# A change to a kernel

A Trainium2 kernel in Tile. Each change is traced through the code before it is run; then its result is given, and at the end why.

## The inputs

From the reference program:

~~~python
D_MODEL = 1024
BATCH = 1
SEQ = 512
DEPTH = 2
NUM_MIXERS = 4
RMS_EPS = 1e-6
ROPE_THETA = 500000.0
ATTN_BLOCK = 128
SSM_D_INNER = 2 * D_MODEL
SSM_HEAD_DIM = 64
SSM_N_HEADS = SSM_D_INNER // SSM_HEAD_DIM
SSM_D_STATE = 128
SSM_N_GROUPS = 8
SSM_CONV = 4
SSM_CHUNK = 128
SSM_BC_DIM = SSM_N_GROUPS * SSM_D_STATE
SSM_CONV_DIM = SSM_D_INNER + 2 * SSM_BC_DIM
SSM_IN_COLS = SSM_D_INNER + SSM_CONV_DIM + SSM_N_HEADS
SSM_DT_MIN = 0.001
SSM_DT_MAX = 0.1
MLA_N_HEADS = 16
MLA_Q_LORA = 3 * D_MODEL // 8
MLA_KV_LORA = D_MODEL // 4
MLA_NOPE_DIM = 128
MLA_ROPE_DIM = 64
MLA_V_DIM = 128
MLA_QK_DIM = MLA_NOPE_DIM + MLA_ROPE_DIM
MLA_WIDTH = MLA_N_HEADS * MLA_V_DIM
MLA_IN_COLS = MLA_Q_LORA + MLA_KV_LORA + MLA_ROPE_DIM + MLA_WIDTH
FOX_N_HEADS = 16
FOX_HEAD_DIM = 128
FOX_WIDTH = FOX_N_HEADS * FOX_HEAD_DIM
FOX_IN_COLS = 3 * FOX_WIDTH + FOX_N_HEADS + FOX_WIDTH
FOX_F_BIAS_MEAN = 3.0
DIL_CONFIGS = ((128, 1), (512, 4), (2048, 16))
DIL_N_HEADS = 8
~~~

The reference program's inputs, by name, type and shape:

~~~text
x: float32 [1, 512, 1024]
norm_w: float32 [2, 1024]
final_norm_w: float32 [1024]
ssm_in_w: float32 [1, 1024, 6176]
ssm_conv_w: float32 [1, 4, 4096]
ssm_conv_b: float32 [1, 4096]
ssm_dt_bias: float32 [1, 32]
ssm_A_log: float32 [1, 32]
ssm_D: float32 [1, 32]
ssm_norm_w: float32 [1, 2048]
ssm_out_w: float32 [1, 2048, 1024]
mla_in_w: float32 [1, 1024, 2752]
mla_q_norm_w: float32 [1, 384]
mla_kv_norm_w: float32 [1, 256]
mla_uq_w: float32 [1, 384, 3072]
mla_ukv_w: float32 [1, 256, 4096]
mla_out_w: float32 [1, 2048, 1024]
fox_in_w: float32 [0, 1024, 8208]
fox_f_bias: float32 [0, 16]
fox_out_w: float32 [0, 2048, 1024]
dil_in_w: float32 [0, 1024, 10240]
dil_out_w: float32 [0, 1024, 1024]
~~~

## The kernel

This version passes the check below. Parts that the changes do not touch are left out, as marked.

~~~python
import functools
import itertools
from contextlib import ExitStack
import numpy as np
import concourse.bass as bass
import concourse.tile as tile
from concourse import mybir
F32 = mybir.dt.float32
F32R = mybir.dt.float32r
AF = mybir.ActivationFunctionType
ALU = mybir.AluOpType
P = 128
T = 512
D = 1024
KD = D // P
NCH = T // P
EPS = 1e-6
NG = 8
NH = 32
MH = 16
QL, KVL = 384, 256
# ... lines 22 to 25 left out
K_N = 2048
U_IN, U_OUT0, U_M1, U_MZ, U_OUT1 = 0, 48, 64, 70, 86
S0P = (13.82, 14.2, 15.4, 15.6, 17.62)
SU = (0.64, 1.42)
P0 = (6.0, 6.8, 11.91, 15.25, 17.25, 24.88, 34.5)
P1 = (1.0, 2.4, 3.8, 12.0, 18.2)
# ... lines 32 to 46 stand in the diff
        self.st = net.st.pop(g)
        tri = lambda ap: ap.rearrange("p (c h) -> p c h", c=NCH)
        self.dt, self.dend, self.dtot = tri(net.dt[:]), tri(net.dend), tri(net.dtot)
        self.xw = self.wk.tile([P, 3, 4, 64], F32, tag="xw", name=net.nm("xw"), bufs=1)
        self.xdt = []
    def cb(self):
        nc, net, wk, v = self.nc, self.net, self.wk, self.nc.vector
        B, C = self.st["B"], self.st["C"]
        ch = lambda ap: ap.rearrange("p (c s) -> p c s", c=NCH)
        pb = net.ssd_aux()
        for c in range(3):
            s = slice(c * P, (c + 1) * P)
            nc.tensor.transpose(pb[:, s], B[:, s], net.ident)
        self.BT = wk.tile([P, 3 * P], F32, tag="BT", name=net.nm("BT"), bufs=1)
        nc.scalar.copy(self.BT[:], pb[:, :3 * P])
        pc = net.ssd_aux()
        for c in range(NCH):
# ... lines 64 to 66 left out
        v.tensor_tensor(ch(cb[:]), ch(pc[:]), net.triu[:, None, :].to_broadcast([P, NCH, P]), op=ALU.mult)
        for L in self.L:
            v.tensor_tensor(L[:], L[:], cb[:], op=ALU.mult)
    def x(self, j):
        nc, net, wk, v = self.nc, self.net, self.wk, self.nc.vector
        x = self.st[f"x{j}"]
        px = net.ssd_aux()
        for c in range(NCH):
# ... lines 75 to 77 left out
        xp = wk.tile([P, NCH, 2, 64], F32, tag="xdt", name=net.nm("xdt"), bufs=2)
        v.tensor_tensor(xp[:], px[:].rearrange("p (c h d) -> p c h d", c=NCH, h=2),
                        self.dt[:, :, h0:h0 + 2].unsqueeze(3).to_broadcast([P, NCH, 2, 64]), op=ALU.mult)
        v.tensor_tensor(self.xw[:, :, 2 * j:2 * j + 2, :], xp[:, :3],
                        self.dend[:, :3, h0:h0 + 2].unsqueeze(3).to_broadcast([P, 3, 2, 64]), op=ALU.mult)
        self.xdt.append(xp)
    def states(self):
        nc, net, wk, v = self.nc, self.net, self.wk, self.nc.vector
        ps = [net.ssd_aux(), net.ssd_aux()]
# ... lines 87 to 91 left out
        for c in range(3):
# ... lines 93 to 95 left out
            else:
                d = self.dtot[:, c, 4 * self.g:4 * self.g + 4].unsqueeze(2).to_broadcast([P, 4, 64])
                v.tensor_tensor(s[:], self.S[-1][:], d, op=ALU.mult)
                v.tensor_tensor(flat(s[:]), pp[c], flat(s[:]), op=ALU.add)
            self.S.append(s)
    def y(self):
        nc, net, wk, v, g = self.nc, self.net, self.wk, self.nc.vector, self.g
        C = self.st["C"]
        yds, yos, Es = [], [], []
        for j in range(2):
            E = wk.tile([P, T], F32, tag="E", name=net.nm("E"), bufs=2)
            h0 = 4 * g + 2 * j
            nc.sync.dma_start(E[:64, :], net.ea_d[h0:h0 + 1, :].to_broadcast([64, T]))
            nc.sync.dma_start(E[64:, :], net.ea_d[h0 + 1:h0 + 2, :].to_broadcast([64, T]))
            Es.append(E)
        for j in range(2):
            yo = net.ssd_aux()
            for c in range(1, NCH):
# ... lines 114 to 117 left out
        for j in range(2):
            yd = net.ps.tile([P, T], F32, tag="yd", name=net.nm("yd"), bufs=2)
            for c in range(NCH):
# ... lines 121 to 125 left out
        for j in range(2):
            E, yo, yd = Es[j], yos[j], yds[j]
            y = net.o16.tile([P, T], F32, tag="o", name=net.nm("y"))
            v.tensor_tensor(E[:, P:], yo[:, P:], E[:, P:], op=ALU.mult)
            d = net.cols[:, C_D + 2 * g + j:C_D + 2 * g + j + 1]
            v.scalar_tensor_tensor(y[:], self.st[f"x{j}"][:], d, yd[:], op0=ALU.mult, op1=ALU.add)
            v.tensor_tensor(y[:, P:], y[:, P:], E[:, P:], op=ALU.add)
            v.tensor_tensor(y[:], y[:], self.st[f"z{j}"][:], op=ALU.mult)
            self.ys.append(y)
class Net:
    def __init__(self, ctx, tc, t):
        self.ctx, self.tc, self.nc, self.t = ctx, tc, tc.nc, t
        self.n = 0
    def nm(self, s):
        self.n += 1
        return f"{s}_{self.n}"
    def build(self):
# ... lines 143 to 146 left out
        self.whi = pool("whi", 3)
        self.wlo = pool("wlo", 3)
        self.act = pool("act", 8)
        self.o16 = pool("o16", 16)
# ... lines 151 to 155 left out
        self.cols = const.tile([P, C_N], F32, name="cols")
        self.ident = const.tile([P, P], F32, name="ident")[:]
        self.rows = const.tile([P, 2 * NH], F32, name="rows")
        self.phase, self.group, self.before, self.head = "", [], [], None
        self.wqueue = nc.sync
        self.wq = []
# ... lines 162 to 167 stand in the diff
        for i in range(16):
            self.wq.append(("w", U_OUT0 + i))
        for i in range(6):
            self.wq.append(("w", U_M1 + i))
        self.wq += [("w", U_MZ + i) for i in range(3)] + [("ua", 0), ("w", U_MZ + 3), ("ub", 0), ("uc", 0), ("w", U_MZ + 4)]
        out = [("w", U_OUT1 + i) for i in range(16)]
        for h in range(14):
            j = h // 2 + 1
            self.wq += [("ua", j)] if h % 2 == 0 else [("ub", j), ("uc", j)]
            if h < 11:
                self.wq.append(("w", U_MZ + 5 + h))
            self.wq += [out.pop(0) for _ in range({11: 1, 12: 1, 13: 2}.get(h, 0))]
        self.wq += out
        with tc.tile_pool(name="ps_s", bufs=1, space=bass.MemoryType.PSUM) as ps, \
                tc.tile_pool(name="ssm", bufs=2) as wk:
            self.ps, self.wk = ps, wk
            self.ssm()
        with tc.tile_pool(name="ps_m", bufs=1, space=bass.MemoryType.PSUM, reuse_waits="tile") as ps, \
                tc.tile_pool(name="mla", bufs=2, reuse_waits="tile") as wk:
# ... lines 187 to 202 stand in the diff
        return i
    def S(self, out, in_, **k):
        if self.phase != "S":
            self.before = self.group
            self.phase, self.group = "S", []
        i = self.nc.scalar.activation(out, in_, AF.Silu, **k)
        self.link(i, self.before)
        self.group.append(i)
        return i
    def sched(self, feed, pieces=()):
        pieces = sorted(pieces, key=lambda p: p[0])
# ... lines 214 to 233 stand in the diff
        raw = self.wraw.tile([P, n], F32, tag="raw", name=self.nm("raw"))
        self.wqueue.dma_start(raw[:], self.t[kind][idx])
        return raw
    def split_weight(self, raw, cuts=()):
        nc = self.nc
        n = raw.shape[1]
        hi = self.whi.tile([P, n], F32R, tag="hi", name=self.nm("whi"))
# ... lines 241 to 247 stand in the diff
        return self.ps.tile([P, n], F32, tag="mm", name=self.nm("mm"), bufs=3)
    def passes(self, w, xh, xl, ks, base=0):
        hi, lo = w
        seq = []
        for k in range(ks):
            c = slice(base + k * P, base + (k + 1) * P)
            seq += [(hi[:, c], xh[k][:]), (hi[:, c], xl[k][:]), (lo[:, c], xh[k][:])]
        return seq
    def gemm(self, ps, w, xh, xl, ks, base=0):
        seq = self.passes(w, xh, xl, ks, base)
        for i, (a, b) in enumerate(seq):
            self.nc.tensor.matmul(ps, a, b, start=i == 0, stop=i == len(seq) - 1)
            if i % 6 == 5 and i < len(seq) - 1:
                yield 6 * 0.216
    def gemm2(self, ps, ws, xh, xl, ks):
        seqs = [self.passes(w, xh, xl, ks) for w in ws]
        for k in range(ks):
            for p, seq in zip(ps, seqs):
                for i in range(3 * k, 3 * k + 3):
                    self.nc.tensor.matmul(p, seq[i][0], seq[i][1], start=i == 0, stop=i == 3 * ks - 1)
# ... lines 268 to 274 stand in the diff
        lo = pool.tile([P, n], F32R, tag=tagp + "l", name=self.nm(tagp + "l"))
        nc.scalar.copy(hi[:], src)
        nc.vector.tensor_tensor(lo[:], src, hi[:].bitcast(F32), op=ALU.subtract)
        return hi, lo
    def rstd_of(self, pssum, n, pool=None, tags=("r0", "rt", "rr")):
# ... lines 280 to 283 left out
        self.E(r0[:], pssum, AF.Ln, scale=1.0 / n)
        self.E(r0[:], r0[:], AF.Exp, scale=-0.5)
        nc.vector.scalar_tensor_tensor(t[:], pssum, -0.5 / n, r0[:], op0=ALU.mult, op1=ALU.mult)
        nc.vector.tensor_tensor(t[:], t[:], r0[:], op=ALU.mult)
        nc.vector.scalar_tensor_tensor(r[:], t[:], 1.5, r0[:], op0=ALU.add, op1=ALU.mult)
        return r
    def eps_of(self, n):
        nc = self.nc
        if n not in self.epst:
            e = self.const.tile([P, 1], F32, name=f"eps{n}")
            nc.vector.memset(e[:], EPS * n / P)
# ... lines 295 to 297 left out
    def sumsq(self, tiles, n, pstag, pool=None, tags=("r0", "rt", "rr"), after=None):
        nc = self.nc
        acc = None
        for x in tiles:
# ... lines 302 to 305 left out
            if acc is None:
                acc = self.nrm.tile([P, T], F32, tag="sqa", name=self.nm("sqa"))
                nc.vector.tensor_scalar(acc[:], sq[:], self.eps_of(n), None, op0=ALU.add)
            else:
                nc.vector.tensor_tensor(acc[:], acc[:], sq[:], op=ALU.add)
        pool = pool or self.nrm
        hi = pool.tile([P, T], F32R, tag=tags[0], name=self.nm("sqh"))
        lo = pool.tile([P, T], F32R, tag=tags[1], name=self.nm("sql"))
        nc.scalar.copy(hi[:], acc[:])
        nc.vector.tensor_tensor(lo[:], acc[:], hi[:].bitcast(F32), op=ALU.subtract)
        ps = self.ps.tile([P, T], F32, tag=pstag, name=self.nm("pssq"), bufs=self.bufs[pstag])
        nc.tensor.matmul(ps[:], self.onesr[:], hi[:], start=True, stop=False)
        nc.tensor.matmul(ps[:], self.onesr[:], lo[:], start=False, stop=True)
        return ps[:]
    def ssm(self):
        tc, nc, t, wk = self.tc, self.nc, self.t, self.wk
        self.epst = {}
        self.st = {}
        self.bufs = {"aux": 3, "yd": 2, "mm": 3}
# ... lines 325 to 330 left out
        self.phase, self.group = "E", [self.head]
        raws = [self.wraw.tile([P, D], F32, tag="raw", name=self.nm("raw")) for _ in range(2)]
        self.wload = 2
        for k in range(KD):
# ... lines 335 to 337 left out
            if k % 2 == 0:
                s = slice(k * P, (k + 2) * P)
                for i, raw in enumerate(raws):
                    nc.sync.dma_start(raw[:, s], t["w"][i, :, s])
# ... lines 342 to 352 left out
        ws = [self.split_weight(raw, (256, 512, 768)) for raw in raws]
        for k in range(KD):
            a = self.o16.tile([P, T], F32R, tag="o", name=self.nm("vh"))
            b = self.o16.tile([P, T], F32R, tag="o", name=self.nm("vl"))
            last = nc.scalar.activation(a[:], self.xs[k][:], AF.Copy, scale=nw[:, k:k + 1])
            if k % 2 == 0:
                for w in ws:
                    next(w)
            nc.vector.scalar_tensor_tensor(b[:], self.xs[k][:], nw[:, k:k + 1], a[:].bitcast(F32), op0=ALU.mult,
                                           op1=ALU.subtract)
# ... lines 363 to 369 stand in the diff
        def norm0():
            pss = self.sumsq([x[:] for x in self.xs], D, "aux", after=last)
            box.append(self.rstd_of(pss, D))
        dt = self.ssm_dt(wdt, aux, vh, vl, lambda: box[0])
        step = lambda: next(dt, None)
        self.sched(self.ssm_in(0, None, None, (vh, vl, lambda: box[0] if box else None, 6)),
                   list(zip(S0P, (step, norm0, step, self.flush, step))))
        r = box[0]
        uh, ul = [], []
        def scaled():
            k = len(uh)
            u = wk.tile([P, T], F32, tag="u", name=self.nm("u"), bufs=3)
            nc.vector.scalar_tensor_tensor(u[:], self.xs[k][:], col(C_NW0 + k), r[:], op0=ALU.mult, op1=ALU.mult)
            a, b = self.split(u[:], "a", self.act)
# ... lines 384 to 387 left out
        for g in range(NG):
            ys, q = [], []
            pieces = [] if g == 0 else [(GN, late)]
            if g == 0:
                begin = lambda: q.append(SSD(self, 0, self.lexp(0), ys))
                pieces += [(SU[0] + SU[1] * k, scaled) for k in range(KD)]
                pieces += [(P0[0], step), (P0[1], step), (P0[1] + 0.1, begin)]
                at = P0[2:]
            else:
                q.append(SSD(self, g, self.lexp(g), ys))
                at = P1
            pieces += [(at[0], lambda: q[0].cb()), (at[1], lambda: q[0].x(0)), (at[2], lambda: q[0].x(1)),
                       (at[3], lambda: q[0].states()), (at[4], lambda: q[0].y())]
            if g + 1 < NG:
                mid = (vh, vl, lambda: r, MID) if g == 0 else (uh, ul, None, 0)
                self.sched(self.ssm_in(g + 1, uh, ul, mid), pieces)
                self.silus(g + 1)
                late = functools.partial(lambda g, ys: gn.extend(self.gnorm(g, ys)), g, ys)
            else:
                self.part = []
                pieces.append((G7, lambda: gn.extend(self.gnorm(g, ys))))
                self.sched(self.out_half(gn, 0, U_OUT0, [t["x"][k] for k in range(KD)]), pieces)
        self.run(self.out_half(gn, 1, U_OUT0, None))
        self.h = self.part
    def out_half(self, o, half, base, resid):
        nc = self.nc
        hs, ls = [], []
        for k in range(8):
            a, b = self.split(o[8 * half + k][:], "a", self.act)
            hs.append(a)
            ls.append(b)
        def add(m, ps):
            if half == 0:
# ... lines 421 to 424 left out
            nc.vector.tensor_tensor(r[:], ps[:], r[:], op=ALU.add)
        for m in range(KD - 2):
            w = self.weight("w", base + 8 * half + m)
            ps = self.mm()
            yield from self.gemm(ps[:], w, hs, ls, 8)
            add(m, ps)
            yield 6 * 0.216
        ws = [self.weight("w", base + 8 * half + m) for m in (KD - 2, KD - 1)]
        ps = [self.mm(), self.mm()]
        yield from self.gemm2([p[:] for p in ps], ws, hs, ls, 8)
        for i in range(2):
            add(KD - 2 + i, ps[i])
    def ssm_dt(self, wdt, aux, vh, vl, r):
        nc, wk, t = self.nc, self.wk, self.t
        w4 = wk.tile([P, KD, 4, NH], F32R, name="w4", bufs=1)
        for i in (0, 2):
            nc.scalar.copy(w4[:, :, i, :], wdt[:])
            nc.vector.tensor_tensor(w4[:, :, i + 1, :], wdt[:], w4[:, :, i, :].bitcast(F32), op=ALU.subtract)
        ps = aux()
# ... lines 444 to 450 left out
        nc.vector.tensor_tensor(d0[:], ps[:], r()[:], op=ALU.mult)
        yield
        pt = aux()
        for c in range(NCH):
            nc.tensor.transpose(pt[:, c * P:(c + 1) * P], d0[:, c * P:(c + 1) * P], self.ident)
        d1 = wk.tile([P, NCH, 4, NH], F32, name="d1", tag="u", bufs=3)
        nc.scalar.copy(d1[:].rearrange("p c a h -> p (c a h)"), pt[:])
        v = nc.vector
        sh = [P, NCH, NH]
        z = small("dz")
        z3 = z[:].rearrange("p (c h) -> p c h", c=NCH)
        v.tensor_tensor(z3, d1[:, :, 0, :], d1[:, :, 1, :], op=ALU.add)
        v.tensor_tensor(z3, z3, self.rows[:, None, 0:NH].to_broadcast(sh), op=ALU.add)
# ... lines 464 to 468 left out
        self.E(e[:], e[:], AF.Exp, scale=-1.0)
        v.tensor_scalar(y[:], e[:], 2.0, None, op0=ALU.add)
        v.reciprocal(y[:], y[:])
        v.tensor_tensor(y[:], y[:], e[:], op=ALU.mult)
        v.tensor_tensor(e[:], y[:], y[:], op=ALU.mult)
        v.tensor_scalar(q[:], e[:], 2.0 / 15, None, op0=ALU.mult)
        for n in (13, 11, 9, 7, 5, 3):
            v.scalar_tensor_tensor(q[:], q[:], 2.0 / n, e[:], op0=ALU.add, op1=ALU.mult)
        v.scalar_tensor_tensor(q[:], q[:], 2.0, y[:], op0=ALU.add, op1=ALU.mult)
        v.scalar_tensor_tensor(dt[:], z[:], 0.0, q[:], op0=ALU.max, op1=ALU.add)
        self.dt = dt
        nea = small("nea", NH)
        self.E(nea[:], self.rows[:, NH:2 * NH], AF.Exp)
        a4 = wk.tile([P, NCH, 4, NH], F32, name="a4", tag="u", bufs=3)
        v.scalar_tensor_tensor(a4[:, :, 0, :], dt[:].rearrange("p (c h) -> p c h", c=NCH), -1.0,
                               nea[:, None, :].to_broadcast(sh), op0=ALU.mult, op1=ALU.mult)
        v.tensor_copy(a4[:, :, 1:, :], a4[:, :, 0:1, :].to_broadcast([P, NCH, 3, NH]))
        a = small("da")
        v.tensor_copy(a[:].rearrange("p (c h) -> p c h", c=NCH), a4[:, :, 0, :])
        yield
        pa = aux()
        for c in range(NCH):
# ... lines 491 to 494 left out
        nc.scalar.copy(acT[:], pa[:])
        self.E(eac[:], acT[:], AF.Exp)
# ... lines 497 to 502 left out
        for c in range(NCH):
            nc.tensor.transpose(pq[:, c * P:(c + 1) * P], acT[:, c * P:(c + 1) * P], self.ident)
        self.ac = small("ac")
        v.tensor_copy(self.ac[:].rearrange("p (c h) -> p c h", c=NCH),
                      pq[:].rearrange("p (c a h) -> p c a h", c=NCH, a=4)[:, :, 0, :])
        pd = aux()
        nc.tensor.matmul(pd[:, 0:P], self.slow, a[:], start=True, stop=True)
        nc.tensor.matmul(pd[:, P:2 * P], self.ones, a[:], start=True, stop=True)
        de = small("dec", 2 * P)
        self.E(de[:], pd[:, :2 * P], AF.Exp)
        self.dend = de[:, :P]
        self.dtot = de[:, P:]
    def ssm_in(self, g, uh, ul, early):
        nc, wk = self.nc, self.wk
        col = lambda i: self.cols[:, i:i + 1]
        out, wait = {}, self.wait
        for i, (name, ct) in enumerate((("B", 16 + g), ("C", 24 + g), ("x0", 2 * g), ("x1", 2 * g + 1),
# ... lines 520 to 535 left out
            wait.append(functools.partial(self.ssm_evac, g, i, name, ct, ps, r, out))
# ... lines 537 to 540 left out
        self.st[g] = out
    def flush(self, n=8):
        while self.wait and n:
            self.wait.pop(0)()
            n -= 1
    def ssm_evac(self, g, i, name, ct, ps, r, out):
        nc, wk = self.nc, self.wk
# ... lines 548 to 550 left out
        src = ps
        if r is not None:
            src = o if i >= 4 else wk.tile([P, T], F32, tag="u", name=self.nm("raw"), bufs=3)
            nc.vector.tensor_tensor(src[:], ps[:], r()[:], op=ALU.mult)
        if i < 4:
            nc.scalar.activation(o[:], src[:], AF.Identity, bias=col(C_CB + ct), scale=col(C_CW + 4 * ct + 3))
            for d in (1, 2, 3):
                nc.vector.scalar_tensor_tensor(o[:, d:], src[:, :T - d], col(C_CW + 4 * ct + 3 - d),
                                               o[:, d:], op0=ALU.mult, op1=ALU.add)
        elif r is None:
            nc.scalar.copy(o[:], ps[:])
    def silus(self, g):
        for n in ("B", "C", "x0", "x1", "z0", "z1"):
            o = self.st[g][n]
            self.S(o[:], o[:])
    def lexp(self, g):
        nc, wk, v = self.nc, self.wk, self.nc.vector
        ac3 = self.ac[:].rearrange("p (c h) -> p c h", c=NCH)
        Ls = []
        for h in range(4):
            hh = 4 * g + h
            L = wk.tile([P, T], F32, tag="L", name=self.nm("L"), bufs=4)
            nc.sync.dma_start(L[:], self.ac_d[hh:hh + 1, :].to_broadcast([P, T]))
            on_act = h < LA[g > 1]
            for c in range(NCH):
                s = slice(c * P, (c + 1) * P)
                if on_act:
                    nc.scalar.activation(L[:, s], L[:, s], AF.Relu, bias=ac3[:, c, hh:hh + 1], scale=-1.0)
                else:
                    v.tensor_scalar(L[:, s], L[:, s], ac3[:, c, hh:hh + 1], 0.0, op0=ALU.subtract, op1=ALU.min)
            self.E(L[:], L[:], AF.Exp, scale=-1.0 if on_act else 1.0)
            Ls.append(L)
        return Ls
    def gnorm(self, g, ys):
        pss = self.sumsq([y[:] for y in ys], 256, "aux")
        r = self.rstd_of(pss, 256)
        for j, y in enumerate(ys):
            self.nc.vector.scalar_tensor_tensor(y[:], y[:], self.cols[:, C_SNW + 2 * g + j:C_SNW + 2 * g + j + 1], r[:],
                                                op0=ALU.mult, op1=ALU.mult)
        return ys
    def bank(self, name):
        return self.ps.tile([P, T], F32, tag="b", name=self.nm(name), bufs=8)
    def mla(self):
        tc, nc, t, wk = self.tc, self.nc, self.t, self.wk
        v = nc.vector
        self.bufs = {"b": 8}
# ... lines 597 to 601 left out
        hd = self.dram.tile([NCH, P, D], F32, name="hd")
        turned = hd[:].rearrange("c (j a) d -> a (c j) d", a=32)
        vh, vl = [], []
        for k in range(KD):
            h = self.h[k]
            a = self.act.tile([P, T], F32R, tag="ah", name=self.nm("vh"))
            b = self.act.tile([P, T], F32R, tag="al", name=self.nm("vl"))
            nc.scalar.activation(a[:], h[:], AF.Copy, scale=col(C_NW1 + k))
            v.scalar_tensor_tensor(b[:], h[:], col(C_NW1 + k), a[:].bitcast(F32), op0=ALU.mult, op1=ALU.subtract)
            vh.append(a)
            vl.append(b)
        cq = []
        pend = []
        for i in range(6):
            w = self.weight("w", U_M1 + i)
            ps = self.bank("mm")
            self.run(self.gemm(ps[:], w, vh, vl, KD))
# ... lines 619 to 621 left out
            if i >= 2:
                for k in (2 * i - 4, 2 * i - 3):
                    ht = wk.tile([P, T], F32, tag="ph", name=self.nm("ht"))
                    v.transpose(ht[:], self.h[k][:])
                    for b in range(4):
                        m = slice(32 * b, 32 * b + 32)
                        nc.sync.dma_start(turned[:, :, k * P + 32 * b:k * P + 32 * b + 32],
                                          ht[m, :].rearrange("a (j b) -> a j b", b=32))
            pend.append(ps)
            while pend and i >= NU:
# ... lines 632 to 649 stand in the diff
            yield from self.gemm(ps[:], w, vh, vl, KD)
            z = self.o16.tile([P, T], F32, tag="o", name=self.nm("z"))
            v.tensor_tensor(z[:], ps[:], r1[:], op=ALU.mult)
            zt.append(z)
            yield 8 * 0.216
# ... lines 655 to 665 stand in the diff
            ps = self.bank("mm")
# ... lines 667 to 699 stand in the diff
            for half in range(2):
                ps = self.bank("mm")
                for c2 in range(2):
                    c = 2 * half + c2
                    s = slice(c * P, (c + 1) * P)
                    seq = []
                    for k in range(2):
                        wc = slice(k * 256, k * 256 + 256)
                        seq += [(kh[k][:, s], wh[:, wc]), (kh[k][:, s], wl[:, wc]), (kl[k][:, s], wh[:, wc])]
                    for i, (a, b) in enumerate(seq):
                        nc.tensor.matmul(ps[:, c2 * 256:(c2 + 1) * 256], a, b, start=i == 0, stop=i == 5)
# ... lines 711 to 722 stand in the diff
            s = slice(b * P, (b + 1) * P)
            ps = self.bank("s")
            if b:
                seq = [(qa, kk[:, 0]), (qa, kk[:, 1]), (qb, kk[:, 0]), (r, k1), (r, k2)]
                for k, (x, y) in enumerate(seq):
# ... lines 728 to 732 left out
                nc.tensor.matmul(both, r[:, s], k12[:, :, :P], start=False, stop=True)
            p = self.res.tile([P, n], F32, tag="res", name=self.nm("p"))
            st = wk.tile([P, 4], F32, tag="st", name=self.nm("st"), bufs=8)
            mask = self.mask[:, T - n:]
            if b == 0:
# ... lines 738 to 756 stand in the diff
                    g = ("sqa", "r0", "rt", "sq")[kb]
                    pl = self.nrm.tile([P, T], F32R, tag=g, name=self.nm("pl"), bufs=SQ if g == "sq" else 1)
                else:
                    pl = wk.tile([P, n], F32R, tag=f"pl{kb}", name=self.nm("pl"), bufs=1)
                pl = pl[:, :n]
                nc.sync.dma_start(pl.bitcast(F32), pd[h % 2][kb * P:(kb + 1) * P, kb * P:])
                back[h, kb] = pl
        def turn(h, kb):
            n = T - kb * P
# ... lines 766 to 779 stand in the diff
            for k, (x, y) in enumerate(seq):
                nc.tensor.matmul(po[:, kb * P:], x, y, start=kb == 0 and k == 0, stop=kb == NCH - 1 and k == 2)
            if kb == NCH - 1:
                v.tensor_tensor(zt[h][:], po[:], zt[h][:], op=ALU.mult)
        def chain(*gs):
            for g in gs:
                yield from g
        self.hh = []
        def out0():
            yield from self.out_tok(zt, 0, hd)
        def norm(tiles, n, cw):
            at = (wk, ("qh", "ql", "s2"))
            pss = self.sumsq([x[:] for x in tiles], n, "b", *at)
            r = self.rstd_of(pss, n, *at)
            hs, ls = [], []
            for i, x in enumerate(tiles):
                v.scalar_tensor_tensor(x[:], x[:], col(cw + i), r[:], op0=ALU.mult, op1=ALU.mult)
                a = wk.tile([P, T], F32R, tag="ch", name=self.nm("ch"), bufs=5)
                b = wk.tile([P, T], F32R, tag="cl", name=self.nm("cl"), bufs=5)
                nc.scalar.copy(a[:], x[:])
                v.tensor_tensor(b[:], x[:], a[:].bitcast(F32), op=ALU.subtract)
                hs.append(a)
                ls.append(b)
            return hs, ls
        def steps(h):
            return [functools.partial(score, h, b) for b in range(NCH)] + [functools.partial(fetch, h)]
        outg = out0()
        self.run(zgemm(0))
        qh, ql = norm(cq[:3], QL, C_QW)
# ... lines 809 to 815 stand in the diff
        nc.scalar.copy(k1[lo, :], kr[lo, :])
        nc.scalar.copy(k2[hi, :], kr[hi, :])
        v.tensor_tensor(k2[lo, :], kr[lo, :], k1[lo, :].bitcast(F32), op=ALU.subtract)
        v.tensor_tensor(k1[hi, :], kr[hi, :], k2[hi, :].bitcast(F32), op=ALU.subtract)
        fa = front_a(0)
        self.run(itertools.islice(fa, 4))
# ... lines 822 to 879 stand in the diff
            r = self.hh[c][n]
            v.tensor_tensor(r[:, a:b], ps[:, a:b], r[:, a:b], op=ALU.add)
            if half == 0:
                return
            st = ss[c]
            sq = self.nrm.tile([P, T], F32, tag="sq", name=self.nm("sqt"), bufs=SQ)
# ... lines 886 to 892 stand in the diff
                x, sm = st[:, m:m + 1], st[:, 1:2]
                self.E(st[:, 4:5], x, AF.Ln, bias=sm)
                self.E(st[:, 5:6], st[:, 4:5], AF.Exp, scale=-0.5)
                v.tensor_scalar(st[:, 6:7], x, sm, -0.5, op0=ALU.add, op1=ALU.mult)
            v.tensor_tensor(r[:, a:b], r[:, a:b], self.fw[n][:, a:b], op=ALU.mult)
            if n == 1 and b == T:
                v.scalar_tensor_tensor(st[:, 7:8], st[:, 5:6], st[:, 6:7], st[:, 5:6], op0=ALU.mult, op1=ALU.mult)
                v.scalar_tensor_tensor(st[:, 8:9], st[:, 7:8], 1.5, st[:, 5:6], op0=ALU.add, op1=ALU.mult)
                r0, r1 = self.hh[c]
                nc.scalar.activation(r0[:], r0[:], AF.Copy, scale=st[:, 8:9])
                nc.sync.dma_start(t["out"][c, :, 0:T], r0[:])
                v.tensor_scalar(r1[:], r1[:], st[:, 8:9], None, op0=ALU.mult)
                nc.scalar.dma_start(t["out"][c, :, T:D], r1[:])
        for n in range(2):
            last = half == 1 and n == 1
            cuts = [(c, 0, T) for c in range(NCH)]
            if last:
                cuts[-1:] = [(NCH - 1, 0, T // 2), (NCH - 1, T // 2, T)]
            ps = [self.bank("ot") for _ in cuts]
# ... lines 912 to 924 stand in the diff
                    step(q, c, w2, n, (4, 5), False, False, a, b)
                    step(q, c, w3, n, (6, 7), False, True, a, b)
                    done(q, c, n, a, b)
                    yield 2.6
def hybrid_ssd_mla_kernel(tc, t):
    with ExitStack() as ctx, tc.manual_schedule(engines={mybir.EngineType.PE}):
# ... lines 931 to 945 left out
def _layout(x, norm_w, final_norm_w, ssm_in_w, ssm_conv_w, ssm_conv_b, ssm_dt_bias, ssm_A_log, ssm_D,
            ssm_norm_w, ssm_out_w, mla_in_w, mla_q_norm_w, mla_kv_norm_w, mla_uq_w, mla_ukv_w, mla_out_w, **_):
# ... lines 948 to 957 left out
    rope = mi[:, 640:704]
    m1 = tiles(np.concatenate([mi[:, :640], rope, rope], 1))
# ... lines 960 to 982 left out
def kernel(**inputs):
# ... lines 984 to 990 left out
    t["out"] = nc.dram_tensor("out_0_dram", (NCH, P, D), F32, kind="ExternalOutput").ap()
# ... lines 992 to 995 left out
~~~

## The check

Each version is built for the chip and then run in the instruction-level simulator with its race detector on. The run must end, and the outputs must be finite and agree with the reference within bounds. A version can fail by a data race, a semaphore race, a deadlock, NaN or inf, wrong values, a read of memory that it has not written, or a refusal by the build. The simulator fills memory that was never written with NaN and refuses most reads of bytes that still belong to an earlier tile. Tile gives a tile its slot at its first write; tiles of one tag take their slots in the order in which the code first writes them, while other ready work may be reordered; a deadlock over slots is found when the kernel is built.

## Change 1, to the kernel above

~~~diff
--- before.py
+++ after.py
@@ -32,15 +32,24 @@
 GN = 16.84
 G7 = 33.0
 SF = (0.6, 1.0, 2.0, 3.2, 8.0)
-SC = (0.0, 0.1, 0.18, 0.28, 0.5)
-TU = (0.02, 0.08, 0.38, 0.55)
-PR = (0.4, 0.56, 0.72, 0.94)
+SC = (0.0, 0.1, 0.18, 0.28, 0.55)
+TU = (0.12, 0.22, 0.46, 0.66)
+PR = (0.28, 0.4, 0.66, 0.94)
+VB = 4.4
+ZS = 0.44
 KO = (3, 4, 5, 8, 10)
 MID = 4
 NU = 1
 LA = (3, 1)
-OA = 8
+OA = 2
 SQ = 2
+class Later:
+    def __init__(self, fn, lag):
+        self.fn, self.lag, self.done = fn, lag, False
+    def now(self):
+        if not self.done:
+            self.done = True
+            self.fn()
 class SSD:
     def __init__(self, net, g, L, ys):
         self.net, self.nc, self.wk, self.g, self.L, self.ys = net, net.nc, net.wk, g, L, ys
@@ -162,6 +171,7 @@
         self.wpos = self.wload = 0
         self.wraws = []
         self.wready = {}
+        self.later, self.wlater, self.cuts = [], [], {}
         for g in range(NG):
             for i in range(6):
                 self.wq.append(("w", U_IN + 6 * g + i))
@@ -187,16 +197,32 @@
             self.ps, self.wk = ps, wk
             with tc.manual_schedule(engines={mybir.EngineType.SP}):
                 self.mla()
-    LOOK = 1
+    lagging = False
+    def defer(self, fn, lag=1):
+        e = Later(fn, lag)
+        if self.lagging:
+            self.later.append(e)
+        else:
+            e.now()
+        return e
+    def tick(self):
+        for e in list(self.later):
+            e.lag -= 1
+            if e.lag <= 0:
+                e.now()
+        self.later = [e for e in self.later if not e.done]
+    look = 1
     def link(self, ins, others):
-        for o in others:
+        for o in () if self.lagging else others:
             self.tc.add_manual_dep(ins.ins, o.ins.name, mybir.DependencyInfo(
                 mybir.DependencyClass.NoSync, mybir.DependencyReason.DATA), reason="table order")
-    def E(self, out, in_, func, **k):
+    def table(self):
         if self.phase != "E":
             pre = self.nc.scalar.preload_act_table_set("natural_log_exp_and_others")
             self.link(pre, self.group)
             self.phase, self.group, self.head = "E", [pre], pre
+    def E(self, out, in_, func, **k):
+        self.table()
         i = self.nc.scalar.activation(out, in_, func, **k)
         self.link(i, [self.head])
         self.group.append(i)
@@ -214,20 +240,26 @@
         done = 0.0
         for cost in feed:
             done += cost
+            self.tick()
             while pieces and pieces[0][0] <= done:
                 pieces.pop(0)[1]()
         for _, fn in pieces:
             fn()
     def weight(self, kind, idx):
         key = (kind, idx)
-        self.prefetch(self.wq.index(key) + 1 + self.LOOK)
-        return self.wready.pop(key)
+        self.prefetch(self.wq.index(key) + 1 + self.look)
+        w, e = self.wready.pop(key)
+        e.now()
+        return w
     def prefetch(self, want):
+        while self.wlater:
+            self.wlater.pop(0).now()
         while self.wload < min(want + 1, len(self.wq)):
             self.wraws.append(self.load_weight(*self.wq[self.wload]))
             self.wload += 1
         while self.wpos < min(want, len(self.wq)):
-            self.wready[self.wq[self.wpos]] = list(self.split_weight(self.wraws.pop(0)))[-1]
+            w = list(self.split_weight(self.wraws.pop(0)))[-1]
+            self.wready[self.wq[self.wpos]] = w, self.wlater[-1]
             self.wpos += 1
     def load_weight(self, kind, idx):
         n = {"w": 1024, "ua": 1024, "ub": 640, "uc": 512}[kind]
@@ -241,7 +273,8 @@
         lo = self.wlo.tile([P, n], F32R, tag="lo", name=self.nm("wlo"))
         for a, b in zip((0, *cuts), (*cuts, n)):
             nc.scalar.copy(hi[:, a:b], raw[:, a:b])
-            nc.vector.tensor_tensor(lo[:, a:b], raw[:, a:b], hi[:, a:b].bitcast(F32), op=ALU.subtract)
+            self.wlater.append(self.defer(functools.partial(
+                nc.vector.tensor_tensor, lo[:, a:b], raw[:, a:b], hi[:, a:b].bitcast(F32), op=ALU.subtract)))
             yield
         yield hi, lo
     def mm(self, n=T):
@@ -268,7 +301,7 @@
             yield 6 * 0.216
     def run(self, g):
         for _ in g:
-            pass
+            self.tick()
     def split(self, src, tagp, pool, n=T, tag=None):
         nc = self.nc
         hi = pool.tile([P, n], F32R, tag=tagp + "h", name=self.nm(tagp + "h"))
@@ -363,7 +396,7 @@
             vh.append(a)
             vl.append(b)
         for i, w in enumerate(ws):
-            self.wready[self.wq[i]] = next(w)
+            self.wready[self.wq[i]] = next(w), self.wlater[-1]
         self.wpos = 2
         self.ssd_aux = aux
         box, self.wait = [], []
@@ -632,18 +665,24 @@
                 o = self.o16.tile([P, T], F32, tag="o", name=self.nm("cq"))
                 v.tensor_tensor(o[:], pend.pop(0)[:], r1[:], op=ALU.mult)
                 cq.append(o)
-        def rope(raw):
+        def swap(raw):
             sw = wk.tile([P, T], F32, tag="rsw", name=self.nm("rsw"), bufs=1)
             for i in range(4):
                 j = i ^ 1
                 nc.gpsimd.dma_start(sw[32 * i:32 * i + 32, :], raw[32 * j:32 * j + 32, :])
+            return sw
+        def rope(raw, sw):
             v.tensor_tensor(raw[:], raw[:], self.cosT, op=ALU.mult)
             v.tensor_tensor(sw[:], sw[:], self.sinT, op=ALU.mult)
             v.tensor_tensor(raw[:], raw[:], sw[:], op=ALU.add)
             return raw
         lo, hi = slice(0, 64), slice(64, 128)
         zt = []
-        F = [{} for _ in range(8)]
+        F = [{"w": []} for _ in range(8)]
+        def settle(f):
+            for e in f["w"]:
+                e.now()
+            f["w"] = []
         def zgemm(i):
             w = self.weight("w", U_MZ + i)
             ps = self.bank("mm")
@@ -655,11 +694,19 @@
         def zsilu(m):
             for i in range(4 * m, 4 * m + 4):
                 self.S(zt[i][:], zt[i][:])
+            if m:
+                self.table()
         def ksplit(src):
             k = wk.tile([P, 2, T], F32R, tag="k", name=self.nm("k"))
             nc.scalar.copy(k[:, 0], src)
-            v.tensor_tensor(k[:, 1], src, k[:, 0].bitcast(F32), op=ALU.subtract)
-            return k
+            return k, self.defer(functools.partial(
+                v.tensor_tensor, k[:, 1], src, k[:, 0].bitcast(F32), op=ALU.subtract))
+        def qsplit(src):
+            a = wk.tile([P, T], F32R, tag="qh", name=self.nm("qh"))
+            b = wk.tile([P, T], F32R, tag="ql", name=self.nm("ql"))
+            nc.scalar.copy(a[:], src)
+            return (a, b), self.defer(functools.partial(
+                v.tensor_tensor, b[:], src, a[:].bitcast(F32), op=ALU.subtract))
         def front_a(j):
             f = F[j]
             w = self.weight("ua", j)
@@ -667,33 +714,43 @@
             yield from self.gemm(ps[:], w, qh, ql, 3)
             raw = wk.tile([P, T], F32, tag="rraw", name=self.nm("rraw"), bufs=1)
             nc.scalar.copy(raw[:], ps[:])
-            rot = rope(raw)
-            s1 = wk.tile([P, T], F32R, tag="s1", name=self.nm("s1"), bufs=1)
-            s2 = wk.tile([P, T], F32R, tag="s2", name=self.nm("s2"), bufs=2)
-            nc.scalar.copy(s1[lo, :], rot[lo, :])
-            nc.scalar.copy(s2[hi, :], rot[hi, :])
-            v.tensor_tensor(s1[hi, :], rot[lo, :], s1[lo, :].bitcast(F32), op=ALU.subtract)
-            v.tensor_tensor(s2[lo, :], rot[hi, :], s2[hi, :].bitcast(F32), op=ALU.subtract)
-            f["r", 0], f["r", 1] = s1, s2
+            sw = swap(raw)
             yield 0.2
             ps = self.bank("mm")
             yield from self.gemm(ps[:], w, qh, ql, 3, 384)
-            f["q", 0] = self.split(ps[:], "q", wk)
+            f["q", 0], e = qsplit(ps[:])
+            f["w"].append(e)
             yield 0.2
             ps = self.bank("mm")
             yield from self.gemm(ps[:], w, kh, kl, 2, 768)
-            f["k", 0] = ksplit(ps[:])
+            f["k", 0], e = ksplit(ps[:])
+            f["w"].append(e)
+            rot = rope(raw, sw)
+            s1 = wk.tile([P, T], F32R, tag="s1", name=self.nm("s1"), bufs=1)
+            s2 = wk.tile([P, T], F32R, tag="s2", name=self.nm("s2"), bufs=2)
+            f["r", 0], f["r", 1] = s1, s2
+            def casts():
+                nc.scalar.copy(s1[lo, :], rot[lo, :])
+                nc.scalar.copy(s2[hi, :], rot[hi, :])
+            def rests():
+                ea.now()
+                v.tensor_tensor(s1[hi, :], rot[lo, :], s1[lo, :].bitcast(F32), op=ALU.subtract)
+                v.tensor_tensor(s2[lo, :], rot[hi, :], s2[hi, :].bitcast(F32), op=ALU.subtract)
+            ea = self.defer(casts, 1)
+            f["w"].append(self.defer(rests, 2))
             yield 1.3
         def front_b(j):
             f = F[j]
             w = self.weight("ub", j)
             ps = self.bank("mm")
             yield from self.gemm(ps[:], w, qh, ql, 3)
-            f["q", 1] = self.split(ps[:], "q", wk)
+            f["q", 1], e = qsplit(ps[:])
+            f["w"].append(e)
             yield 0.2
             ps = self.bank("mm")
             yield from self.gemm(ps[:], w, kh, kl, 2, 384)
-            f["k", 1] = ksplit(ps[:])
+            f["k", 1], e = ksplit(ps[:])
+            f["w"].append(e)
             yield 1.3
             wh, wl = self.weight("uc", j)
             f["v"] = []
@@ -711,12 +768,14 @@
                 va = wk.tile([P, T], F32R, tag="va", name=self.nm("va"), bufs=3)
                 vb = wk.tile([P, T], F32R, tag="vb", name=self.nm("vb"), bufs=3)
                 nc.scalar.copy(va[:], ps[:])
-                v.tensor_tensor(vb[:], ps[:], va[:].bitcast(F32), op=ALU.subtract)
+                f["w"].append(self.defer(functools.partial(
+                    v.tensor_tensor, vb[:], ps[:], va[:].bitcast(F32), op=ALU.subtract)))
                 f["v"].append((va, vb))
                 yield 1.3
         pd = [self.dram.tile([T, T], F32, name=f"pd{i}") for i in range(2)]
         def score(h, b):
             f, i = F[h // 2], h % 2
+            settle(f)
             (qa, qb), kk = f["q", i], f["k", i]
             r = f["r", i]
             n = P * (b + 1)
@@ -738,19 +797,26 @@
                 v.tensor_tensor(p[:], ps[:, P:2 * P], mask, op=ALU.add)
                 mask = p[:]
             v.tensor_tensor_reduce(p[:], ps[:, :n], mask, -SCALE, 3.0e38, ALU.add, ALU.min, st[:, 0:1])
-            self.E(p[:], p[:], AF.Exp, scale=-1.0, bias=st[:, 0:1], accum_out=st[:, 1:2])
-            v.reciprocal(st[:, 2:3], st[:, 1:2])
-            v.tensor_scalar(p[:], p[:], st[:, 2:3], None, op0=ALU.mult)
-            pb = wk.tile([P, T], F32, tag="pb", name=self.nm("pb"))
-            v.transpose(pb[:, :n], p[:])
-            turned = pd[h % 2][:].rearrange("(j a) q -> a j q", a=32)
-            for i in range(4):
-                q = b * P + 32 * i
-                nc.sync.dma_start(turned[:, :n // 32, q:q + 32],
-                                  pb[32 * i:32 * i + 32, :n].rearrange("a (j q) -> a j q", q=32))
+            p_exp = self.defer(functools.partial(
+                self.E, p[:], p[:], AF.Exp, scale=-1.0, bias=st[:, 0:1], accum_out=st[:, 1:2]))
+            def finish():
+                p_exp.now()
+                v.reciprocal(st[:, 2:3], st[:, 1:2])
+                v.tensor_scalar(p[:], p[:], st[:, 2:3], None, op0=ALU.mult)
+                pb = wk.tile([P, T], F32, tag="pb", name=self.nm("pb"))
+                v.transpose(pb[:, :n], p[:])
+                turned = pd[h % 2][:].rearrange("(j a) q -> a j q", a=32)
+                for i in range(4):
+                    q = b * P + 32 * i
+                    nc.sync.dma_start(turned[:, :n // 32, q:q + 32],
+                                      pb[32 * i:32 * i + 32, :n].rearrange("a (j q) -> a j q", q=32))
+            ends.append(self.defer(finish, 2))
+        ends = []
         parts, acc = [[] for _ in range(MH)], {}
         back = {}
         def fetch(h):
+            while ends:
+                ends.pop(0).now()
             for kb in range(NCH):
                 n = T - kb * P
                 if h % 2:
@@ -766,14 +832,17 @@
             pl = back[h, kb]
             ph = wk.tile([P, T], F32R, tag="ph", name=self.nm("ph"))
             nc.scalar.copy(ph[:, :n], pl.bitcast(F32))
-            v.tensor_tensor(pl, pl.bitcast(F32), ph[:, :n].bitcast(F32), op=ALU.subtract)
-            parts[h].append((ph, pl))
+            e = self.defer(functools.partial(
+                v.tensor_tensor, pl, pl.bitcast(F32), ph[:, :n].bitcast(F32), op=ALU.subtract))
+            parts[h].append((ph, pl, e))
         def product(h, kb):
             f, i, n = F[h // 2], h % 2, T - kb * P
             if kb == 0:
                 acc[h] = self.bank("po")
             po = acc[h]
-            ph, pl = parts[h][kb]
+            settle(f)
+            ph, pl, e = parts[h][kb]
+            e.now()
             va, vb = f["v"][kb // 2]
             s = slice((kb % 2) * 256 + i * P, (kb % 2) * 256 + (i + 1) * P)
             seq = [(va[:, s], ph[:, :n]), (vb[:, s], ph[:, :n]), (va[:, s], pl[:, :n])]
@@ -809,7 +878,7 @@
         self.run(zgemm(1))
         kh, kl = norm(cq[3:5], KVL, C_KW)
         self.run(zgemm(2))
-        kr = rope(cq[5])
+        kr = rope(cq[5], swap(cq[5]))
         k12 = wk.tile([P, 2, T], F32R, name="k12", bufs=1)
         k1, k2 = k12[:, 0], k12[:, 1]
         lo, hi = slice(0, 64), slice(64, 128)
@@ -822,58 +891,66 @@
         self.run(zgemm(3))
         zsilu(0)
         self.run(fa)
-        self.sched(chain(front_b(0), zgemm(4)), list(zip(SF, steps(0))))
-        for h in range(MH):
-            if h and h % 4 == 0:
-                zsilu(h // 4)
-            feed, cost = [], 0.0
-            j = h // 2 + 1
-            if h < 14:
-                feed.append(front_a(j) if h % 2 == 0 else front_b(j))
-                cost += 5.2 if h % 2 == 0 else 5.9
-            if h < 11:
-                feed.append(zgemm(5 + h))
-                cost += 5.2
-            if h >= 11:
-                k = KO[h - 11]
-                feed.append(itertools.islice(outg, k))
-                cost += 1.3 * k
-            at = SC if h + 1 < MH else ()
-            pieces = [(x * cost, fn) for x, fn in zip(at, steps(h + 1))]
-            pieces += [(x * cost, functools.partial(turn, h, b)) for b, x in enumerate(TU)]
-            pieces += [(x * cost, functools.partial(product, h, b)) for b, x in enumerate(PR)]
-            self.sched(chain(*feed), pieces)
-        self.run(outg)
-        self.run(self.out_tok(zt, 1, None))
+        E = mybir.EngineType
+        with self.tc.manual_schedule(engines={E.SP, E.DVE, E.Activation, E.Pool}):
+            self.lagging, self.look = True, 2
+            self.sched(chain(front_b(0), zgemm(4)), list(zip(SF, steps(0))))
+            for h in range(MH):
+                feed, cost = [], 0.0
+                j = h // 2 + 1
+                if h < 14:
+                    feed.append(front_a(j) if h % 2 == 0 else front_b(j))
+                    cost += 5.2 if h % 2 == 0 else 5.9
+                if h < 11:
+                    feed.append(zgemm(5 + h))
+                    cost += 5.2
+                if h >= 11:
+                    k = KO[h - 11]
+                    feed.append(itertools.islice(outg, k))
+                    cost += 1.3 * k
+                at = SC if h + 1 < MH else ()
+                pieces = [(x * cost, fn) for x, fn in zip(at, steps(h + 1))]
+                pieces += [(x * cost, functools.partial(turn, h, b)) for b, x in enumerate(TU)]
+                at = [x * cost for x in PR]
+                if h % 2 and h < 14:
+                    at[1] = min(at[1], VB)
+                pieces += [(x, functools.partial(product, h, b)) for b, x in enumerate(at)]
+                if h and h % 4 == 0:
+                    pieces.append((ZS * cost, functools.partial(zsilu, h // 4)))
+                if h == 10:
+                    pieces.append((0.8 * cost, functools.partial(self.cut, zt, 0, 4)))
+                self.sched(chain(*feed), pieces)
+            self.run(outg)
+            self.run(self.out_tok(zt, 1, None))
+    def cut(self, o, half, n):
+        done = self.cuts.setdefault(half, [])
+        while len(done) < min(n, 8):
+            src = o[8 * half + len(done)][:]
+            a = self.act.tile([P, T], F32R, tag="ah", name=self.nm("ah"))
+            b = self.act.tile([P, T], F32R, tag="al", name=self.nm("al"))
+            self.nc.scalar.copy(a[:], src)
+            done.append((a, b, self.defer(functools.partial(
+                self.nc.vector.tensor_tensor, b[:], src, a[:].bitcast(F32), op=ALU.subtract))))
     def out_tok(self, o, half, hd):
         nc, wk, v, t = self.nc, self.wk, self.nc.vector, self.t
-        hs, ls = [], []
-        def ready(n):
-            while len(hs) < min(n, 8):
-                a, b = self.split(o[8 * half + len(hs)][:], "a", self.act)
-                hs.append(a)
-                ls.append(b)
-        ready(OA)
-        if half == 0:
-            for c in range(NCH):
-                r = [self.o16.tile([P, T], F32, tag="o", name=self.nm("hr")) for _ in range(2)]
-                for n in range(2):
-                    nc.sync.dma_start(r[n][:], hd[c, :, n * T:(n + 1) * T])
-                self.hh.append(r)
-        else:
+        self.cut(o, half, OA)
+        hl = self.cuts[half]
+        if half:
             self.fw = [wk.tile([P, T], F32, tag=g, name=self.nm("fw"), bufs=1) for g in ("rraw", "rsw")]
             for n in range(2):
                 nc.sync.dma_start(self.fw[n][:], t["fw"][:, n * T:(n + 1) * T])
             ss = [wk.tile([P, 16], F32, name=f"ss{c}", bufs=1) for c in range(NCH)]
-            e = wk.tile([P, 1], F32, name="epsd", bufs=1)
-            v.memset(e[:], EPS)
+            ed = wk.tile([P, 1], F32, name="epsd", bufs=1)
+            v.memset(ed[:], EPS)
         def step(ps, c, w, n, ks, start, stop, a=0, b=T):
             hi, lo = w
             s = slice(c * P, (c + 1) * P)
             seq = []
             for q, k in enumerate(ks):
                 m = slice(q * T + a, q * T + b)
-                seq += [(hs[k][:, s], hi[:, m]), (ls[k][:, s], hi[:, m]), (hs[k][:, s], lo[:, m])]
+                x, y, e = hl[k]
+                e.now()
+                seq += [(x[:, s], hi[:, m]), (y[:, s], hi[:, m]), (x[:, s], lo[:, m])]
             for i, (x, y) in enumerate(seq):
                 nc.tensor.matmul(ps[:, a:b], x, y, start=start and i == 0, stop=stop and i == 5)
         def done(ps, c, n, a=0, b=T):
@@ -886,7 +963,7 @@
             m = 2 * n + (a > 0)
             nc.scalar.activation(sq[:, a:b], r[:, a:b], AF.Square, scale=D ** -0.5, accum_out=st[:, m:m + 1])
             if n == 0:
-                v.tensor_tensor(st[:, 1:2], st[:, 0:1], e[:], op=ALU.add)
+                v.tensor_tensor(st[:, 1:2], st[:, 0:1], ed[:], op=ALU.add)
             elif b < T:
                 v.tensor_tensor(st[:, 1:2], st[:, 1:2], st[:, m:m + 1], op=ALU.add)
             else:
@@ -912,13 +989,23 @@
             base = U_OUT1 + 8 * half + 4 * n
             for u in range(2 if last else 4):
                 w = self.weight("w", base + u)
-                ready(2 * u + 2 + OA)
+                self.cut(o, half, 2 * u + 2 + OA)
+                if half == 0 and n == 0 and u == 2:
+                    for _, _, e in hl:
+                        e.now()
+                    for c in range(NCH):
+                        r = [self.o16.tile([P, T], F32, tag="o", name=self.nm("hr")) for _ in range(2)]
+                        for m in range(2):
+                            nc.sync.dma_start(r[m][:], hd[c, :, m * T:(m + 1) * T])
+                        self.hh.append(r)
                 for q, (c, a, b) in zip(ps, cuts):
                     step(q, c, w, n, (2 * u, 2 * u + 1), u == 0, u == 3, a, b)
                     if b == T:
                         yield 1.3
                     if u == 3:
                         done(q, c, n)
+                if half == 0 and n == 1:
+                    self.cut(o, 1, 2 * u + 2)
             if last:
                 w2, w3 = self.weight("w", base + 2), self.weight("w", base + 3)
                 for q, (c, a, b) in zip(ps, cuts):
~~~

### Trace

1. Hunks, in order.
- Constants: SC, TU, PR and OA change; VB and ZS are new; class `Later` is added.
- Net: `later`, `wlater`, `cuts`, `defer` and `tick` are added; `link` adds nothing while lagging; `look` becomes an instance value; `table` is split from `E`.
- `sched` and `run` tick. `weight` and `prefetch` carry a deferred entry with each weight (tags raw, hi, lo).
- `split_weight` defers the `lo` residual. The first two `wready` entries become pairs.
- `swap` and `rope` are separated (tags rraw, rsw). `ksplit`, `qsplit`, s1/s2 and vb residuals are deferred.
- `score` defers Exp and `finish`; `fetch` drains `ends`; `turn` defers the pl residual; `product` settles.
- The head loop runs under manual order for SP, DVE, Activation and Pool with `look = 2`.
- `cut` replaces `ready` (tags ah, al). The hr loads move to n == 0, u == 2. Half 1 is cut during half 0.

2. Is any weight residual read before it is written? `weight` pops `w, e` and calls `e.now()`. `cuts` is empty in `prefetch`, so there is one entry per weight, and `self.wlater[-1]` is it. In ssm nothing lags, so `e.now()` runs at once and the list is non-empty. Closed.

3. Do q, k, r and v residuals precede their matmuls? `score` and `product` both call `settle(f)`; `rests` starts with `ea.now()`. The pl residual is forced by `e.now()` in `product`. `fetch` drains `ends`, and each `finish` begins with `p_exp.now()`. These reads are covered.

4. Can `cut(zt, 0, 4)` at h = 10 take an ah slot while `zgemm(15)` still needs vh? The act pool has 8 slots, filled by vh. Cost is 10.4, threshold 8.32. front_a yields 1.296 + 0.2 + 1.296 + 0.2 + 1.3 = 4.292; the z gemm yields three times 1.296, reaching 8.18, below 8.32. The next yield reaches 9.908, after all 24 matmuls. The margin is thin but the order holds.

5. Does cutting half 1 early read unfinished zt? outg yields 4 per u. Totals after h = 11..15 are 3, 7, 12, 20, 30. The n == 1, u == 0 cut follows yield 20, inside h = 15: zt[8], zt[9] are final. Cuts after 24 and 28 take zt[10..13], also final. The cut after yield 32 falls in `self.run(outg)`, after product(15, 3). The ah slots 0 and 1 were last read by the u == 0 steps just issued. Sound.

6. hr tiles need o16 slots of zt[0..7]. At u == 2, `cut(o, half, 2 * u + 2 + OA)` asks for 8, and all entries are then forced, so every reader precedes the loads.

7. va has 3 slots. For h odd with cost 11.1, front_b yields reach 1.296, 1.496, 2.796, 4.096, 5.396. product(h, 1) at 4.4 is issued after the second new va copy, which needs the slot that product frees. Is it a cycle? product(h, 1) needs ph from turn(h, 1), whose threshold 2.44 puts its Activation copy and its residual ahead of that va copy. TensorE reaches product without needing the new va. Activation stalls, then continues. No cycle.

8. ph has 2 slots. turn 2 comes after product 0, turn 3 after product 1 (0.66 against at most 0.4). Fine. For p, the size of pool res is set in left-out lines; at h = 14 three are live at once, and nothing printed shows a shortage.

9. Now the weight slots with `look = 2`. `self.whi = pool("whi", 3)` and `pool("wlo", 3)` are unchanged. `weight(i)` calls `prefetch(i + 3)`, which splits indices up to i + 2, so i, i+1 and i+2 fill the three hi slots. This requires that i-1 has no later reader in TensorE's order. Where is a weight held across another `weight` call?
- front_a(0) is held over zgemm(3), but there look is still 1: a, a+1, a+2. Three slots suffice.
- outg suspends inside its cuts loop with `w` held.

10. Run h = 11. The wq tail, with o the index of the first OUT1 weight: o = out0, o+1 = ("ua", 7), o+2 = out1, o+3 = ("ub", 7), o+4 = ("uc", 7). `KO[0]` is 3, so `islice(outg, 3)` takes weight o and issues steps c = 0, 1, 2. Step c = 3 still has to read hi[o] and lo[o]. weight(o) split up to o+2: hi slots hold o, o+1, o+2.

11. Run h = 12. The feed is front_a(7), then `islice(outg, 4)`. front_a first calls `self.weight("ua", 7)`: want = o+1+1+2 = o+4, so o+3 is split. Its `nc.scalar.copy(hi[:, a:b], raw[:, a:b])` is not deferred and is the first write of a fourth hi tile. It must wait for one of the three held slots: the last reader of hi[o+1] is the third gemm of front_a(7), that of hi[o] is the matmul of outg step c = 3, and hi[o+2] is read later still.

12. Can TensorE reach either of the first two? Its order is manual, set in `hybrid_ssd_mla_kernel`. Cost is 5.2 + 5.2 = 10.4, so turn(12, 0) is at 1.248 and product(12, 0) at 2.912. front_a yields 1.296, 1.496, 2.792, 2.992, 4.292; product(12, 0) is issued at 2.992, and outg resumes only after 4.292. product(12, 0) reads ph, written by `nc.scalar.copy(ph[:, :n], ...)` in turn(12, 0). That copy is on Activation, now also in manual order, behind the blocked hi copy.

13. The cycle: hi copy of o+3 waits for a held slot, which the third gemm of front_a(7) would free first and outg step c = 3 after it; both sit behind product(12, 0) on TensorE; product waits for the ph copy; the ph copy sits behind the hi copy on Activation. Before the change look was 1, splitting only to o+2 at this point, so the fourth tile did not arise. The VectorE residual cannot help, since it also needs the new hi.

14. Any earlier stop? At the switch to look 2, weight ub0 at a+2 splits a+3 and a+4, while a and a+1 have finished all readers. In h = 0..10 feeds run one after another with no held weight. Nothing else precedes h = 12.

15. Forecast: the slot cycle on tag hi in head 12 follows from printed counts and both manual orders, on every schedule. The build should report it as a deadlock before values or races come into play.

Verdict before the run: it deadlocks (chance of passing: 5 in 100).

### Result

The version deadlocked.

~~~text
DeadlockException: Deadlock detected!
Tile whi_1433_7065 (needed by I-7067, InstTensorCopy from kernel.py::275) is waiting for a slot of tag 'hi' of pool 'whi' (bufs=3); all of that tag's slots are held by whi_1384_6858, whi_1409_6954, whi_1429_7030.
Tile s_1454_7151 (needed by I-7152, InstMatmult from kernel.py::787) is waiting for a slot of tag 'b' of pool 'ps_m' (bufs=8); all of that tag's slots are held by mm_1435_7068, mm_1445_7108, ot_1424_7024, ot_1425_7025, ot_1426_7026, s_1436_7076, s_1439_7084, s_1448_7131.
If the tiles on a line above must be live at the same time, raise bufs= for their tag or give some of them another tag.
  line 1079, in kernel: with tile.TileContext(nc) as tc:
~~~

## Trying a fix

Steps 9 to 13 found this: whi_1433 is the split of ("ub", 7), and the three whi tiles holding tag hi are OUT1 weight 0, ("ua", 7) and OUT1 weight 1. The second line names the TensorE end: s_1454, a score bank, waits earlier than product(12, 0), behind the same stalled Activation queue.

~~~diff
--- before.py
+++ after.py
@@ -898,4 +898,6 @@
             for h in range(MH):
                 feed, cost = [], 0.0
+                if h == 12:
+                    self.look = 1
                 j = h // 2 + 1
                 if h < 14:
~~~

In head 12, ("ua", 7) now splits nothing past OUT1 weight 1, so three hi slots suffice; the next split follows step c = 3. In head 13, splitting OUT1 weight 2 can take the slot of ("ub", 7), whose matmuls are already issued, while OUT1 weight 1 stays held. No space is added. The remaining risk is a later fault that this stop hid, for instance in pool res or in the early cuts of half 1. Chance of passing: 71 in 100.

The patched version passed the check.

The run confirms that three hi slots suffice once the distance drops; it was not made on a chip. The doubts about pool res and the early cuts of half 1 did not come true. The patch cures the fault, but gives up `look = 2` from head 12 to the end. Only heads 12 and 13 begin with `out_tok` suspended on a weight still to be read and then call `weight` from another feed, so heads 14 and 15 and the tail lose lookahead they could keep, though no run tested a return to 2.

## Why change 1 failed

A split that finds all slots held, one of them by a suspended `out_tok` that has still to read its weight, must not stand, in the manual order of Activation, ahead of work that TensorE needs before it reaches a read that frees a slot. With `bufs=3` the fourth live weight is such a split. `KO = (3, 4, 5, 8, 10)` creates that suspension at the end of heads 11 and 12, with step c = 3 unissued. Before the change `LOOK = 1` stopped the splits one weight earlier, and Activation was not in manual order, so a waiting copy need not hold back other ready copies.

TensorE's end of the cycle is a bank. front_a(7) and the scores of head 13 precede the resumed `out_tok`. Behind the hi copy Activation evacuates no `mm` bank. The lo residual ticks at the first yield, ahead of the first `tensor_tensor_reduce` of head 13's scores, so VectorE stalls too and the `s` banks stay held. Three `ot`, two `mm` and three `s` fill the 8 banks of tag 'b'; the fourth score finds none.

On a chip. The build stops while the instructions are being ordered, so no program exists and nothing reaches a chip.

The trace in hindsight. The forecast was right. Steps 10 and 11 decided it: three yields leave c = 3 unissued, and the want of o+4 splits a fourth weight. The message confirms that part.

The chain in steps 12 and 13 is incomplete. "product waits for the ph copy" is a real later block, but TensorE stops one piece earlier, at score(13, 3). Its key is the same, 0.28 × 10.4 = 2.912, and it stands first in the list under a stable sort. What it lacks is a bank of tag 'b', a count the trace never made.

Step 8 rested on left-out lines for the size of pool res. The patched version's pass settles that doubt, the thin margin of step 4 and the va ordering of step 7, for this check.

To carry over. When a prefetch distance grows or more engines are put in manual order, count the slots of the weight tag at every point where a generator is suspended holding a weight while another feed calls `weight`. Then count the PSUM banks that fill once the evacuating engines stall behind that copy.
